# A change to a kernel

A Trainium2 kernel in Tile for eight cores. Each change is traced through the code before it is run; then its result is given, and at the end why.

## The inputs

From the reference program:

~~~python
D_MODEL = 1024
BATCH = 1
SEQ = 512
DEPTH = 2
GRID_W = 64
CTX_LEN = 256
HEAD_DIM = 64
MIX_W = D_MODEL
POOL_W = MIX_W // 4
POOL_WINDOWS = (2, 4, 8, 16)
POOL_GW = POOL_W // len(POOL_WINDOWS)
ATT_W = MIX_W // 2
ATT_HEADS = ATT_W // HEAD_DIM
ATT_KV_HEADS = max(1, ATT_HEADS // 4)
ATT_GROUP = ATT_HEADS // ATT_KV_HEADS
ATT_KV_W = ATT_KV_HEADS * HEAD_DIM
WINDOW = 128
ATT_BLOCK = 128
HG_VW = MIX_W - POOL_W - ATT_W
HG_HEADS = HG_VW // HEAD_DIM
HG_DK = HEAD_DIM
HG_DV = HEAD_DIM
HG_KW = HG_HEADS * HG_DK
HG_CHUNK = 64
IN_SIZES = (POOL_W, ATT_W, ATT_KV_W, ATT_KV_W, HG_KW, HG_KW, HG_KW, HG_VW, HG_VW)
IN_W = sum(IN_SIZES)
D_FF = 4 * D_MODEL
ROPE_BASE = 10000.0
EPS = 1e-6
NEG_BIG = -1e30
kernel_name = "hybrid_pool_swa_hgrn2_prefix_dit"
_drawn_inputs = setup_float32
def setup_float32(seed: int = 0) -> dict:
    key = jax.random.key(0)
    ks = jax.random.split(key, 20)
    nrm = lambda k, shape, s: jax.random.normal(k, shape, jnp.float32) * s
    return {
        'x': nrm(ks[0], (BATCH, SEQ, D_MODEL), 1.0),
        'c': nrm(ks[1], (BATCH, D_MODEL), 1.0),
        'ctx': nrm(ks[2], (BATCH, CTX_LEN, D_MODEL), 1.0),
        'c_ctx': nrm(ks[3], (D_MODEL,), 1.0),
        'w_ada': nrm(ks[4], (DEPTH, D_MODEL, 6 * D_MODEL), D_MODEL ** -0.5),
        'b_ada': nrm(ks[5], (DEPTH, 6 * D_MODEL), 0.02),
        'norm1_w': 1.0 + nrm(ks[6], (DEPTH, D_MODEL), 0.1),
        'w_in': nrm(ks[7], (DEPTH, D_MODEL, IN_W), D_MODEL ** -0.5),
        'pool_w': nrm(ks[8], (DEPTH, len(POOL_WINDOWS), POOL_GW, POOL_GW), POOL_GW ** -0.5),
        'pool_scale': 1.0 + nrm(ks[9], (DEPTH, POOL_W), 0.1),
        'attn_sink': nrm(ks[10], (DEPTH, ATT_HEADS), 0.5),
        'hg_lower': nrm(ks[11], (DEPTH, 2, HG_KW), 0.5),
        'hg_norm_w': 1.0 + nrm(ks[12], (DEPTH, HG_DV), 0.1),
        'w_out': nrm(ks[13], (DEPTH, MIX_W, D_MODEL), MIX_W ** -0.5),
        'norm2_w': 1.0 + nrm(ks[14], (DEPTH, D_MODEL), 0.1),
        'w_mlp1': nrm(ks[15], (DEPTH, D_MODEL, D_FF), D_MODEL ** -0.5),
        'w_mlp2': nrm(ks[16], (DEPTH, D_FF, D_MODEL), D_FF ** -0.5),
        'final_norm_w': 1.0 + nrm(ks[17], (D_MODEL,), 0.1),
    }
def setup_float32(seed=0):
    import zlib
    import numpy as np
    out = dict(_drawn_inputs(seed))
    spreads = {}
    factors = {'attn_sink': 8.0, 'hg_lower': 8.0}
    for name, (base, spread) in spreads.items():
        noise = np.random.default_rng([zlib.crc32(name.encode()), seed]).standard_normal(out[name].shape)
        drawn = base * np.exp(spread * noise) if base else spread * noise
        out[name] = __import__('jax').numpy.asarray(drawn.astype(out[name].dtype))
    for name, factor in factors.items():
        out[name] = (out[name] * factor).astype(out[name].dtype)
    return out
def setup_inputs():
    return {k: jnp.asarray(v).astype(jnp.bfloat16) for k, v in setup_float32(0).items()}
~~~

## The kernel

This version passes the check below.

~~~python
from concourse import mybir, bass
import numpy as np
import ml_dtypes
AF = mybir.ActivationFunctionType
ALU = mybir.AluOpType
AX = mybir.AxisListType
BF = mybir.dt.bfloat16
F32 = mybir.dt.float32
U16 = mybir.dt.uint16
G8 = [list(range(8))]
ALL = ("core_a", "core_b", "hbm")
EPS = 1e-6
CH = 32
BIG = 1e36
def input_shard_spec():
    return {
        "x": (None, ALL, None),
        "ctx": (None, ALL, None),
        "w_ada": (None, None, ALL),
        "b_ada": (None, ALL),
        "w_mlp1": (None, None, ALL),
        "w_mlp2": (None, ALL, None),
        "attn_sink": (None, ALL),
        "hg_lower": (None, None, ("core_a", "core_b")),
        "pool_scale": (None, ALL),
    }
def _bf16_consts():
    parts = {}
    i = np.arange(128)
    parts["avg"] = np.full((128, 128), 1.0 / 128)
    parts["mprev"] = np.where(i[None, :] >= i[:, None], 0.0, -1e30)
    parts["mnext"] = np.where(i[None, :] <= i[:, None], 0.0, -1e30)
    rot = np.zeros((128, 128))
    for o in range(128):
        if o % 32 < 16:
            rot[o + 16, o] = -1.0
        else:
            rot[o - 16, o] = 1.0
    parts["rot"] = rot
    sel = np.zeros((128, 4, 64))
    for t in range(4):
        for p in range(128):
            sel[p, t, t * 16 + p % 16] = 1.0
    parts["sel"] = sel.reshape(128, 256)
    parts["ones64"] = np.full((128, 32), 1.0 / 64)
    vm = np.zeros((128, 4, 32))
    for p in range(128):
        vm[p, p // 32, :] = 1.0
    parts["vmask"] = vm.reshape(128, 128)
    n = 512
    inv = 10000.0 ** (-np.arange(0, 32, 2, dtype=np.float64) / 32)
    pos = np.arange(n)
    ar = (pos // 64)[None, :] * inv[:, None]
    ac = (pos % 64)[None, :] * inv[:, None]
    ang = np.concatenate([ar, ar, ac, ac], 0)
    sc = np.concatenate([np.full(64, 0.125), np.ones(64)])[:, None]
    parts["cos"] = np.concatenate([np.cos(ang)] * 2, 0) * sc
    parts["sin"] = np.concatenate([np.sin(ang)] * 2, 0) * sc
    off, o, arrs = {}, 0, []
    for k, v in parts.items():
        off[k] = (o, v.shape[1])
        o += v.shape[1]
        arrs.append(v)
    return np.concatenate(arrs, 1).astype(ml_dtypes.bfloat16), off
def _f32_consts():
    mf = np.zeros((128, 128), np.float32)
    mb = np.zeros((128, 128), np.float32)
    hf = np.zeros((128, 8), np.float32)
    for t in range(128):
        mid = t // CH * CH + CH // 2
        if t >= mid:
            mf[mid:t + 1, t] = 1.0
            mb[mid:t, t] = -1.0
        else:
            mf[t + 1:mid, t] = -1.0
            mb[t:mid, t] = 1.0
        hf[t, t // (CH // 2)] = 1.0
    return np.concatenate([mf, mb, hf], 1)
def _mask_consts():
    s = np.arange(128)[:, None]
    t = np.arange(128)[None, :]
    same = s // CH == t // CH
    return np.stack([same & (s <= t), same & (s >= t)], 1).astype(np.uint16).reshape(128, 256)
def _bands():
    out = np.zeros((4, 128, 5, 128))
    s = np.arange(128)[:, None]
    t = np.arange(128)[None, :]
    for g, w in enumerate((2, 4, 8, 16)):
        h = w // 2
        eye = (s == t)
        inw = (s >= t - h) & (s < t + h)
        out[g, :, 0] = inw / w - eye
        cf = np.minimum(t + h, 1 << 30) - np.maximum(t - h, 0)
        out[g, :, 1] = inw / cf - eye
        cl = np.minimum(t + h, 128) - (t - h)
        out[g, :, 2] = inw / cl - eye
        out[g, :, 3] = ((s - 128 >= t - h) & (s - 128 < t + h)) / w
        out[g, :, 4] = ((s + 128 >= t - h) & (s + 128 < t + h)) / w
    return out.reshape(4, 128, 640).astype(ml_dtypes.bfloat16)
def kernel(tc, ins, outs):
    nc = tc.nc
    act, dve, pool_e, pe = nc.scalar, nc.vector, nc.gpsimd, nc.tensor
    pid = nc.sync.partition_id()
    act.preload_act_table_set("natural_log_exp_and_others")
    with tc.sbuf_pool(name="sb", bufs=1) as sb, tc.psum_pool(name="ps", bufs=1) as ps:
        cnt = [0]
        inlayer = [None]
        def T(shape, dt=BF, name="t", tag=None, bufs=None):
            cnt[0] += 1
            if tag is None:
                if inlayer[0] is None:
                    tag = "%s_%d" % (name, cnt[0])
                else:
                    base = name if name != "t" else "%s_%s_%s" % (name, "x".join(map(str, shape)), "f" if dt == F32 else "b")
                    n = inlayer[0].get(base, 0)
                    inlayer[0][base] = n + 1
                    tag = "%s_%d" % (base, n)
            return sb.tile(shape, dt, name=tag if inlayer[0] is None else "%s_%d" % (name, cnt[0]), tag=tag, bufs=bufs)
        def P1():
            return ps.tile([128, 512], F32, name="p1", tag="p1", bufs=2)
        def P2():
            return ps.tile([128, 1024], F32, name="p2", tag="p2", bufs=2)
        junk = ps.tile([128, 512], F32, name="junk", tag="junk", bufs=1)
        def dep(a, b):
            tc.add_manual_dep(a.ins, b.ins.name, mybir.DependencyInfo(mybir.DependencyClass.Sync, mybir.DependencyReason.DATA), reason="paced")
        def warm(n, after, src=None):
            with tc.high_priority(offset=-3000):
                for _ in range(n):
                    r = cb[:, 0:512] if src is None else src
                    m = pe.matmul(junk[:, 0:r.shape[1]], lhsT=ident, rhs=r, start=True, stop=True)
                    dep(m, after)
        gate_inst = [None]
        def ld(out, in_):
            i = nc.sync.dma_start(out=out, in_=in_)
            if gate_inst[0] is not None:
                dep(i, gate_inst[0])
        wada0 = T([128, 8, 768], name="wada", tag="wada")
        def ld_wada(w, l, j):
            ld(w[:, :, j * 256:(j + 1) * 256], ins["w_ada"][l, :, j * 256:(j + 1) * 256].rearrange("(k p) c -> p k c", p=128))
        ld_wada(wada0, 0, 0)
        Vc = T([16, 128])
        ld(Vc[0:8], ins["c"][0, :].rearrange("(k p) -> k p", p=128))
        ld(Vc[8:16], ins["c_ctx"][:].rearrange("(k p) -> k p", p=128))
        id_d = nc.inline_tensor(np.eye(128).astype(ml_dtypes.bfloat16), name="idc")
        idt = T([128, 128])
        ld(idt[:], id_d[:, :])
        ident = idt[:]
        xb = T([96, 1024], name="xb", tag="gm")
        ld(xb[0:64], ins["x"][0])
        ld(xb[64:96], ins["ctx"][0])
        ld_wada(wada0, 0, 1)
        ld_wada(wada0, 0, 2)
        cbn, off = _bf16_consts()
        cb_d = nc.inline_tensor(cbn, name="cbc")
        cb = T([128, cbn.shape[1]])
        def C(n):
            return cb[:, off[n][0]:off[n][0] + off[n][1]]
        wada = [wada0]
        Vn = T([44, 128])
        ld(Vn[0:12], ins["b_ada"][:, :].rearrange("l (j p) -> (l j) p", p=128))
        ld(Vn[12:28], ins["norm1_w"][:, :].rearrange("l (j p) -> (l j) p", p=128))
        ld(Vn[28:44], ins["norm2_w"][:, :].rearrange("l (j p) -> (l j) p", p=128))
        VT = T([128, 44], F32)
        def load_ada1():
            w = T([128, 8, 768], name="wada", tag="wada")
            for j in range(3):
                ld_wada(w, 1, j)
            wada.append(w)
        Wqk, Wn, Wg, Wo, W1, W2 = [], [], [], [], [], []
        sinkT, plw, vecs_in = [], [], []
        def col(l, o, n):
            return ins["w_in"][l][:, bass.ds(o, n)].rearrange("(k p) c -> p k c", p=128)
        def load_qk(l):
            a = T([128, 8, 128], name="wqk", tag="wqk")
            ld(a[:, :, 0:64], col(l, pid * 64 + 256, 64))
            ld(a[:, :, 64:128], col(l, (pid // 4) * 64 + 768, 64))
            Wqk.append(a)
        def load_in(l):
            wi = ins["w_in"][l]
            if l == 1:
                load_qk(l)
            b = T([128, 8, 352], name="wn", tag="wn")
            for i, (o, n) in enumerate(((1024, 64), (1280, 64), (1536, 64))):
                ld(b[:, :, i * 64:(i + 1) * 64], col(l, (pid // 2) * 64 + o, 64))
            ld(b[:, :, 192:224], col(l, pid * 32 + 1792, 32))
            ld(b[:, :, 224:288], col(l, (pid // 4) * 64 + 896, 64))
            ld(b[:, :, 288:352], col(l, (pid // 2) * 64, 64))
            Wn.append(b)
        def load_g(l):
            wi = ins["w_in"][l]
            g = T([128, 8, 256], name="wg", tag="wg")
            ld(g[:], wi[:, 2048:2304].rearrange("(k p) c -> p k c", p=128))
            Wg.append(g)
            s = T([128, 1])
            ld(s[:], ins["attn_sink"][l:l + 1, :].to_broadcast([128, 1]))
            pw = T([64, 32])
            ld(pw[:], ins["pool_w"][l, bass.ds(pid // 2, 1), :, bass.ds((pid % 2) * 32, 32)].rearrange("g c d -> (g c) d"))
            sc = T([32, 1])
            ld(sc[:], ins["pool_scale"][l, :].rearrange("(p o) -> p o", o=1))
            h = T([128, 1])
            for i in range(2):
                ld(h[i * 64:(i + 1) * 64], ins["hg_norm_w"][l, :].rearrange("(p o) -> p o", o=1))
            f = T([128, 4], F32, tag="vec%d" % l)
            vecs_in.append((sc, h))
            sinkT.append((f, s))
            plw.append(pw)
        def prep(l, after):
            sc, h = vecs_in[l]
            f = sinkT[l][0]
            dep(dve.tensor_copy(f[0:32, 2:3], sc[:]), after)
            dep(dve.tensor_copy(f[:, 3:4], h[:]), after)
        def load_out(l):
            o = T([128, 8, 1024], name="wo", tag="wo")
            wo = ins["w_out"][l]
            ld(o[0:64], wo[256:768, :].rearrange("(r p) c -> p r c", p=64))
            ld(o[64:96], wo[768:1024, :].rearrange("(r p) c -> p r c", p=32))
            ld(o[96:128], wo[0:256, :].rearrange("(r p) c -> p r c", p=32))
            Wo.append(o)
        def load_mlp(l):
            a = T([128, 8, 512], name="w1", tag="w1")
            ld(a[:], ins["w_mlp1"][l].rearrange("(k p) c -> p k c", p=128))
            b = T([128, 4, 1024], name="w2", tag="w2")
            ld(b[:], ins["w_mlp2"][l].rearrange("(k p) c -> p k c", p=128))
            W1.append(a), W2.append(b)
        cf = T([128, 264], F32)
        cf_d = nc.inline_tensor(_f32_consts(), name="cfc")
        mk = T([128, 2, 128], U16)
        mk_d = nc.inline_tensor(_mask_consts(), name="mkc")
        bd = T([128, 5, 128])
        bd_d = nc.inline_tensor(_bands(), name="bdc")
        hl = T([128, 2, 2, 64])
        def load_consts():
            ld(cb[:], cb_d[:, :])
            ld(cf[:], cf_d[:, :])
            ld(mk[:].rearrange("p a b -> p (a b)"), mk_d[:, :])
            ld(bd[:].rearrange("p a b -> p (a b)"), bd_d[bass.ds(pid // 2, 1), :, :].rearrange("g p f -> (g p) f"))
            ld(hl[:].rearrange("p a b c -> p (a b c)"), ins["hg_lower"][:, :, :].rearrange("a b c -> (a b c)")[None, :].to_broadcast([128, 256]))
        load_qk(0)
        AT = T([128, 2, 6, 128], name="AT")
        pool_e.memset(AT[:], 0.0)
        mallT = [T([128, 8, 12], name="mall") for _ in range(2)]
        hTl = [T([128, 8, 512], name="hTl") for _ in range(2)]
        hTc = [T([128, 8, 256], name="hTc") for _ in range(2)]
        mix = [T([128, 8, 96], name="mix"), T([128, 8, 64], name="mix")]
        rsl = [T([128, 4, 1024], name="rsl")] * 2
        rsc = T([128, 2, 1024], name="rsc")
        fin = hTl[0]
        shared = [t[:] for t in mallT + hTl + hTc + mix + [rsl[0], rsc]]
        with tc.collective(replica_groups=G8, shared_outs=shared, sems=28) as cc:
            sems = list(cc.sems)
            def bcast(dst, src, **kw):
                s = sems.pop()
                inc = cc.remote_dma_broadcast_einops(dst, src, remote_sem=s, **kw)
                return lambda: cc.wait_inc(s, inc, acquire=[dst])
            def AG(dst, src):
                return bcast(dst, src, repeat="R p f -> S p R f")
            def AGT2(dst, src):
                ws = [bcast(dst[:, 4 * i:4 * i + 4].rearrange("p k (r t) -> p k r t", r=8), src[:, 4 * i:4 * i + 4], repeat="R p k t -> S p k R t") for i in range(2)]
                return lambda: [w() for w in ws]
            def AGT(dst, src):
                return bcast(dst[:].rearrange("p k (r t) -> p k r t", r=8), src[:], repeat="R p k t -> S p k R t")
            def sigm(r, z, tmp):
                act.activation(tmp, z, AF.Exp, scale=-1.0)
                act.activation(tmp, tmp, AF.Ln, bias=1.0)
                act.activation(r, tmp, AF.Exp, scale=-1.0)
            cz = T([128, 16], F32)
            ct = T([128, 16], F32)
            sil = T([128, 2, 8])
            vp = P1()
            pe.matmul(vp[:, 0:16], lhsT=Vc[:], rhs=ident[0:16, 0:16], start=True, stop=True)
            dve.tensor_scalar(cz[:], vp[:, 0:16], -43.0, None, ALU.max)
            sigm(ct[:], cz[:], ct[:])
            dve.tensor_tensor(sil[:].rearrange("p a b -> p (a b)"), cz[:], ct[:], ALU.mult)
            def vecs():
                vp = P1()
                pe.matmul(vp[:, 0:44], lhsT=Vn[:], rhs=ident[0:44, 0:44], start=True, stop=True)
                dve.tensor_copy(VT[:], vp[:, 0:44])
            bT = [VT[:, 0:6], VT[:, 6:12]]
            nw = [[VT[:, 12 + 8 * l:20 + 8 * l], VT[:, 28 + 8 * l:36 + 8 * l]] for l in range(2)]
            def ada_mm(l, p, js):
                for j in js:
                    for k in range(8):
                        pe.matmul(p[:, j * 2:(j + 1) * 2], lhsT=wada[l][:, k, j * 128:(j + 1) * 128], rhs=sil[:, :, k], start=(k == 0), stop=(k == 7))
            def ada(l, p=None):
                if p is None:
                    p = P1()
                    ada_mm(l, p, range(6))
                m = T([128, 6, 2], name="mT")
                r = dve.tensor_tensor(m[:], p[:, 0:12].rearrange("p (j c) -> p j c", c=2), bT[l][:, :, None].to_broadcast([128, 6, 2]), ALU.add)
                w = AG(mallT[l][:], m[:].rearrange("p j c -> p (j c)"))
                return w, r
            def ada_post(l):
                m = mallT[l][:].rearrange("p r (j c) -> p (r j) c", c=2)
                r = {}
                for i in range(2):
                    A = T([128, 8, 2], F32)
                    B = T([128, 8, 2], F32)
                    dve.scalar_tensor_tensor(A[:], m[:, (3 * i + 1) * 8:(3 * i + 2) * 8, :], 1.0, nw[l][i][:, :, None].to_broadcast([128, 8, 2]), ALU.add, ALU.mult)
                    dve.tensor_copy(B[:], m[:, 3 * i * 8:(3 * i + 1) * 8, :])
                    r["A%d" % i], r["B%d" % i] = A, B
                return r
            def ada_gate(l, r, i):
                m = mallT[l][:].rearrange("p r (j c) -> p (r j) c", c=2)
                sec = m[:, (3 * i + 2) * 8:(3 * i + 3) * 8, :]
                gm = T([128, 8, 96], name="gm", tag="gm")
                pool_e.tensor_copy(gm[:, :, 0:64], sec[:, :, 0:1].to_broadcast([128, 8, 64]))
                pool_e.tensor_copy(gm[:, :, 64:96], sec[:, :, 1:2].to_broadcast([128, 8, 32]))
                g = T([96, 1024], name="gate", tag="gate%d" % i)
                for hf in range(2):
                    p = P1()
                    for k in range(4):
                        pe.matmul(p[0:96, k * 128:(k + 1) * 128], lhsT=gm[:, hf * 4 + k, :], rhs=ident, start=True, stop=True)
                    act.copy(g[:, hf * 512:(hf + 1) * 512], p[0:96])
                r["G%d" % i] = g
            gate_mm = [None]
            xr = T([96, 1024], F32, name="xr")
            xn = T([96, 1024], name="xn")
            st = T([96, 8], F32, name="st")
            epst = T([128, 1], F32)
            dve.memset(epst[:], EPS)
            def sqsum(a, b, hf):
                cs = slice(hf * 512, (hf + 1) * 512)
                act.activation(xn[a:b, cs], xr[a:b, cs], AF.Square, scale=1.0 / 32, accum_out=st[a:b, hf:hf + 1])
            def rstd_fin(a, b):
                dve.tensor_tensor(st[a:b, 2:3], st[a:b, 0:1], st[a:b, 1:2], ALU.add)
                act.activation(st[a:b, 3:4], st[a:b, 2:3], AF.Ln, bias=epst[a:b])
                act.activation(st[a:b, 4:5], st[a:b, 3:4], AF.Exp, scale=-0.5)
            def xnorm(a, b):
                for hf in range(2):
                    cs = slice(hf * 512, (hf + 1) * 512)
                    dve.tensor_scalar(xn[a:b, cs], xr[a:b, cs], st[a:b, 4:5], None, ALU.mult)
            def modT(a, b, A, B, c):
                n = b - a
                p = P1()
                h = T([128, 8, n], name="hown")
                for k in range(8):
                    pe.matmul(p[:, k * n:(k + 1) * n], lhsT=xn[a:b, k * 128:(k + 1) * 128], rhs=ident[a:b, a:b], start=True, stop=True)
                pv = p[:, 0:8 * n].rearrange("p (k t) -> p k t", k=8)
                if A is None:
                    act.copy(h[:], pv)
                    return h
                hm_ = T([128, 8, n], name="hmod", tag="hmod%d" % n)
                dve.tensor_tensor(hm_[:], pv, A[:, :, c:c + 1].to_broadcast([128, 8, n]), ALU.mult)
                dve.tensor_tensor(h[:], hm_[:], B[:, :, c:c + 1].to_broadcast([128, 8, n]), ALU.add)
                return h
            def resid(p, a, b, G):
                for hf in range(2):
                    cs = slice(hf * 512, (hf + 1) * 512)
                    ty = T([96, 512], F32, name="ty", tag="ty%d" % hf)
                    dve.tensor_tensor(ty[a:b], p[hf][a:b, :], G[a:b, cs], ALU.mult)
                    dve.tensor_tensor(xr[a:b, cs], xr[a:b, cs], ty[a:b], ALU.add)
                    sqsum(a, b, hf)
            act.activation(xn[:], xb[:], AF.Square, scale=1.0 / 32, accum_out=st[:, 0:1])
            act.activation(st[:, 3:4], st[:, 0:1], AF.Ln, bias=epst[0:96])
            act.activation(st[:, 4:5], st[:, 3:4], AF.Exp, scale=-0.5)
            for hf in range(2):
                cs = slice(hf * 512, (hf + 1) * 512)
                dve.tensor_scalar(xn[:, cs], xb[:, cs], st[:, 4:5], None, ALU.mult)
            vecs()
            adp = P1()
            ada_mm(0, adp, range(4))
            dve.tensor_copy(xr[:], xb[:])
            raw_l = modT(0, 64, None, None, 0)
            wl = AGT(hTl[0], raw_l)
            raw_c = modT(64, 96, None, None, 1)
            wc = AGT(hTc[0], raw_c)
            ada_mm(0, adp, range(4, 6))
            w, gate_inst[0] = ada(0, adp)
            warm(11, gate_inst[0], wada[0][:, 0, 0:512])
            load_in(0)
            load_consts()
            load_g(0)
            gate_inst[0] = None
            w()
            mods = [ada_post(0), None]
            md = mods[0]
            wl()
            wc()
            for k in range(8):
                dve.tensor_scalar(hTl[0][:, k, :], hTl[0][:, k, :], md["A0"][:, k, 0:1], md["B0"][:, k, 0:1], ALU.mult, ALU.add)
            for k in range(8):
                dve.tensor_scalar(hTc[0][:, k, :], hTc[0][:, k, :], md["A0"][:, k, 1:2], md["B0"][:, k, 1:2], ALU.mult, ALU.add)
            own_l = T([128, 8, 64])
            own_c = T([128, 8, 32])
            for o, rw, c in ((own_l, raw_l, 0), (own_c, raw_c, 1)):
                n = 64 if c == 0 else 32
                pool_e.tensor_tensor(o[:], rw[:], md["A0"][:, :, c:c + 1].to_broadcast([128, 8, n]), ALU.mult)
                pool_e.tensor_tensor(o[:], o[:], md["B0"][:, :, c:c + 1].to_broadcast([128, 8, n]), ALU.add)
            for l in range(2):
                inlayer[0] = {}
                ctxq = l == 0
                nt = 96 if ctxq else 64
                md = mods[l]
                def gates():
                    gp = P1()
                    for m in range(2):
                        for k in range(8):
                            pe.matmul(gp[:, m * 96:m * 96 + 64], lhsT=Wg[l][:, k, m * 128:(m + 1) * 128], rhs=own_l[:, k, :], start=(k == 0), stop=(k == 7))
                        if ctxq:
                            for k in range(8):
                                pe.matmul(gp[:, m * 96 + 64:m * 96 + 96], lhsT=Wg[l][:, k, m * 128:(m + 1) * 128], rhs=own_c[:, k, :], start=(k == 0), stop=(k == 7))
                    gz = T([128, 2, nt], F32, name="gz")
                    gr = T([128, 2, nt], F32, name="gr")
                    gs = T([128, 8, nt], name="gs")
                    dve.tensor_scalar(gz[:], gp[:, 0:192].rearrange("p (m t) -> p m t", m=2)[:, :, 0:nt], -43.0, None, ALU.max)
                    sigm(gr[:], gz[:], gr[:])
                    dve.scalar_tensor_tensor(gz[:], gz[:], sinkT[l][0][:, 3:4], gr[:], ALU.mult, ALU.mult)
                    for r in range(8):
                        q = (r % 4) * 32
                        pool_e.tensor_copy(gs[64:96, r, :], gz[q:q + 32, r // 4, :])
                    ada_gate(l, md, 0)
                    ada_gate(l, md, 1)
                    return gs
                if l == 1:
                    prep(1, gate_mm[0])
                    gs = gates()
                    wl()
                HL, HC = hTl[0], hTc[0]
                qkl = P1()
                for k in range(8):
                    first_mm = pe.matmul(qkl[:], lhsT=Wqk[l][:, k, :], rhs=HL[:, k, :], start=(k == 0), stop=(k == 7))
                    if k == 0:
                        gate_inst[0] = first_mm
                sv, inlayer[0] = inlayer[0], None
                if l == 0:
                    load_out(0)
                load_mlp(l)
                if l == 0:
                    load_ada1()
                gate_inst[0] = None
                inlayer[0] = sv
                qb = T([128, 512], name="qb")
                qbi = act.copy(qb[:], qkl[:])
                rp = P1()
                pe.matmul(rp[:], lhsT=C("rot"), rhs=qb[:], start=True, stop=True)
                t1 = T([128, 512])
                t2 = T([128, 512])
                dve.tensor_tensor(t1[:], qb[:], C("cos"), ALU.mult)
                dve.tensor_tensor(t2[:], rp[:], C("sin"), ALU.mult)
                qT = T([64, 512], name="qT")
                kT = T([64, 512], name="kT")
                dve.tensor_tensor(qT[:], t1[0:64], t2[0:64], ALU.add)
                dve.tensor_tensor(kT[:], t1[64:128], t2[64:128], ALU.add)
                zc = T([128, 6, 192], F32, name="zc", tag="x8")
                nat = T([128, 6, 160], name="nat")
                def proj_pair(g):
                    p = P2()
                    for i in range(2):
                        ti = 2 * g + i
                        for k in range(8):
                            if ti < 2:
                                lh = HC[:, k, ti * 128:(ti + 1) * 128]
                            else:
                                lh = HL[:, k, (ti - 2) * 128:(ti - 1) * 128]
                            pe.matmul(p[:, i * 512:i * 512 + 352], lhsT=lh, rhs=Wn[l][:, k, :], start=(k == 0), stop=(k == 7))
                    pv = p[:].rearrange("p (t c) -> p t c", t=2)
                    sl = slice(2 * g, 2 * g + 2)
                    dve.tensor_scalar(zc[:, sl, :], pv[:, :, 0:192], -43.0, None, ALU.max)
                    act.copy(nat[:, sl, :], pv[:, :, 192:352])
                sg = T([128, 6, 192], F32, name="sg", tag="x4b")
                tmp = T([128, 6, 192], F32, name="tmp", tag="x4c")
                hq = T([128, 6, 64], name="hq")
                kk = T([128, 6, 128], name="kk")
                qt = T([128, 6, 2, 64], name="qt")
                kt = T([128, 6, 2, 64], name="kt")
                vb = T([128, 6, 4, 32], name="vb")
                ZT = T([128, 6, 2, 128], name="ZT")
                Hs = T([128, 48], F32, name="Hs")
                U = T([128, 32, 24], F32, name="U", tag="x2")
                if l == 1:
                    gg = T([128, 6, 128], F32, name="gg")
                    lb = T([128, 2, 64], F32)
                    oml = T([128, 2, 64], F32)
                    dep(dve.tensor_tensor(lb[:], hl[:, 1], hl[:, 0], ALU.subtract), qbi)
                    dve.tensor_scalar(lb[:], lb[:], -43.0, None, ALU.max)
                    sigm(lb[:], lb[:], oml[:])
                    dve.tensor_scalar(oml[:], lb[:], -1.0, 1.0, ALU.mult, ALU.add)
                gsgn = -1.0 if l == 0 else 1.0
                rslot = {0: 0, 1: 16, 2: 8}
                last_k = [None]
                def hg_group(g):
                    sl = slice(2 * g, 2 * g + 2)
                    act.activation(tmp[:, sl], zc[:, sl], AF.Exp, scale=-1.0)
                    act.activation(tmp[:, sl], tmp[:, sl], AF.Ln, bias=1.0)
                    warm(2, act.activation(sg[:, sl], tmp[:, sl], AF.Exp, scale=-1.0))
                    dve.tensor_tensor(hq[:, sl], zc[:, sl, 0:64], sg[:, sl, 0:64], ALU.mult)
                    if l == 0:
                        dve.tensor_scalar(kk[:, sl], sg[:, sl, 64:192], -1.0, 1.0, ALU.mult, ALU.add)
                        gsrc = tmp[:, sl, 64:192]
                    else:
                        fv = sg[:, sl, 64:192]
                        bc = lambda a: a[:].rearrange("p a b -> p (a b)")[:, None, :].to_broadcast([128, 2, 128])
                        dve.tensor_tensor(fv, fv, bc(oml), ALU.mult)
                        dve.tensor_tensor(fv, fv, bc(lb), ALU.add)
                        dve.tensor_scalar(kk[:, sl], fv, -1.0, 1.0, ALU.mult, ALU.add)
                        act.activation(gg[:, sl], fv, AF.Ln)
                        gsrc = gg[:, sl]
                    pool_e.tensor_tensor(vb[:, sl], nat[:, sl, None, 0:32].to_broadcast([128, 2, 4, 32]), C("vmask").rearrange("p (c v) -> p c v", c=4)[:, None, :, :].to_broadcast([128, 2, 4, 32]), ALU.mult)
                    ep = P1()
                    epv = ep[:, 0:256].rearrange("p (d t c) -> p d t c", d=2, t=2)
                    for d in range(2):
                        pe.matmul(ep[:, d * 128:(d + 1) * 128], lhsT=cf[:, d * 128:(d + 1) * 128], rhs=gsrc[:, :, d * 64:(d + 1) * 64], start=True, stop=True)
                    for i in range(2):
                        pe.matmul(ep[:, 256 + i * 8:256 + (i + 1) * 8], lhsT=gsrc[:, i, :], rhs=cf[:, 256:264], start=True, stop=True)
                    eq = T([128, 2, 2, 64], F32, name="eq", tag="eq", bufs=2)
                    ek = T([128, 2, 2, 64], F32, name="ek", tag="ek", bufs=2)
                    act.activation(ek[:], epv.rearrange("p d t c -> p t d c"), AF.Exp, scale=-gsgn)
                    act.activation(eq[:], epv.rearrange("p d t c -> p t d c"), AF.Exp, scale=gsgn)
                    ki = dve.scalar_tensor_tensor(kt[:, sl].rearrange("p t d c -> p (t d c)"), ek[:].rearrange("p t d c -> p (t d c)"), BIG, kk[:, sl].rearrange("p t c -> p (t c)"), ALU.min, ALU.mult)
                    warm(2, ki)
                    last_k[0] = ki
                    for d in range(2):
                        dve.scalar_tensor_tensor(qt[:, sl, d, :], eq[:, :, d, :], BIG, hq[:, sl, :], ALU.min, ALU.mult)
                    up = P1()
                    for i in range(2):
                        pe.matmul(up[:, i * 128:(i + 1) * 128], lhsT=kt[:, 2 * g + i].rearrange("p d c -> p (d c)"), rhs=vb[:, 2 * g + i].rearrange("p c v -> p (c v)"), start=True, stop=True)
                    rs_ = rslot[g]
                    dve.tensor_copy(Hs[0:64, 16 * g:16 * g + 16], ep[0:64, 256:272])
                    dve.tensor_copy(Hs[64:128, 2 * rs_:2 * rs_ + 16], ep[64:128, 256:272][:, ::-1])
                    uv = up[:, 0:256].rearrange("p (c v) -> p v c", v=32)
                    act.copy(U[0:64, :, 8 * g:8 * g + 8], uv[0:64])
                    act.copy(U[64:128, :, rs_:rs_ + 8], uv[64:128][:, :, ::-1])
                    if ctxq or g > 0:
                        zp = P1()
                        for i in range(2):
                            pe.matmul(zp[:, i * 256:i * 256 + 128], lhsT=qt[:, 2 * g + i].rearrange("p d c -> p (d c)"), rhs=ident, start=True, stop=True)
                            pe.matmul(zp[:, i * 256 + 128:i * 256 + 256], lhsT=kt[:, 2 * g + i].rearrange("p d c -> p (d c)"), rhs=ident, start=True, stop=True)
                        act.copy(ZT[:, sl].rearrange("p t a b -> p (t a b)"), zp[:])
                        aps = [P1(), P1()]
                        for i in range(2):
                            for d in range(2):
                                r = slice(d * 64, d * 64 + 64)
                                pe.matmul(aps[d][:, i * 128:(i + 1) * 128], lhsT=ZT[r, 2 * g + i, 1, :], rhs=ZT[r, 2 * g + i, 0, :], start=True, stop=True)
                        for d in range(2):
                            dve.copy_predicated(AT[:, d, sl], mk[:, None, d, :].to_broadcast([128, 2, 128]), aps[d][:, 0:256].rearrange("p (t s) -> p t s", t=2))
                def qk_ctx():
                    qkc = P1()
                    for k in range(8):
                        pe.matmul(qkc[:, 0:256], lhsT=Wqk[l][:, k, :], rhs=HC[:, k, :], start=(k == 0), stop=(k == 7))
                    kcT = T([64, 256], name="kcT")
                    dve.tensor_copy(kcT[:], qkc[64:128, 0:256])
                    qcT = None
                    if ctxq:
                        qcT = T([64, 256], name="qcT")
                        dve.tensor_scalar(qcT[:], qkc[0:64, 0:256], 0.125, None, ALU.mult)
                    return kcT, qcT
                msrc = T([128, 8, nt], name="msrc")
                hm = T([128, 8], F32)
                sinkf, sinkb = sinkT[l]
                def att(i, qsrc, blocks, dst):
                    n = len(blocks)
                    w_ = n * 128
                    sp = P2()
                    for j, (ka, m, va) in enumerate(blocks):
                        o = sp[:, j * 128:(j + 1) * 128]
                        pe.matmul(o, lhsT=qsrc, rhs=ka, start=True, stop=m is None)
                        if m is not None:
                            pe.matmul(o, lhsT=ident, rhs=m, start=False, stop=True)
                    pe.matmul(sp[:, w_:w_ + 1], lhsT=C("avg"), rhs=sinkb[:], start=True, stop=True)
                    warm(1, dve.reduce_max(hm[:, i:i + 1], sp[:, 0:w_ + 1], axis=AX.X, negate=True))
                    den = T([128, 2], F32)
                    PW = T([128, 648], name="PW", tag="PW", bufs=3)
                    PT_ = T([128, 640], name="PT", tag="PT", bufs=2)
                    act.activation(PW[:, 0:w_ + 1], sp[:, 0:w_ + 1], AF.Exp, bias=hm[:, i:i + 1], accum_out=den[:, 0:1])
                    warm(1, dve.reciprocal(den[:, 1:2], den[:, 0:1]))
                    dve.tensor_scalar(PW[:, 0:w_], PW[:, 0:w_], den[:, 1:2], None, ALU.mult)
                    tp = ps.tile([128, 512], F32, name="pt", tag="pt", bufs=1)
                    tb = tp[:, 0:320].bitcast(BF)
                    for j in range(n):
                        pe.transpose(tb[:, j * 128:(j + 1) * 128], PW[:, j * 128:(j + 1) * 128], ident)
                    if i % 2:
                        act.copy(PT_[:, 0:w_], tb[:, 0:w_])
                    else:
                        dve.tensor_copy(PT_[:, 0:w_], tb[:, 0:w_])
                    op_ = P1()
                    for j, (ka, m, va) in enumerate(blocks):
                        pe.matmul(op_[0:64, 0:128], lhsT=va, rhs=PT_[:, j * 128:(j + 1) * 128], start=(j == 0), stop=(j == n - 1))
                    return dve.tensor_copy(dst, op_[0:64, 0:128].rearrange("p (s t) -> p s t", t=dst.shape[2]))
                def att_lat(t):
                    bl = list(cblk)
                    if t > 0:
                        bl.append((kT[:, (t - 1) * 128:t * 128], C("mprev"), nat[:, 2 + t - 1, 32:96]))
                    bl.append((kT[:, t * 128:(t + 1) * 128], None, nat[:, 2 + t, 32:96]))
                    if t < 3:
                        bl.append((kT[:, (t + 1) * 128:(t + 2) * 128], C("mnext"), nat[:, 2 + t + 1, 32:96]))
                    att(t, qT[:, t * 128:(t + 1) * 128], bl, msrc[0:64, 2 * t:2 * t + 2, 0:64])
                def hg_out(tiles, cs):
                    op = P1()
                    for n, ti in enumerate(tiles):
                        o = op[0:32, n * 128:(n + 1) * 128]
                        va = nat[:, ti, 0:32]
                        pe.matmul(o, lhsT=va, rhs=AT[:, 0, ti, :], start=True, stop=False)
                        pe.matmul(o, lhsT=va, rhs=AT[:, 1, ti, :], start=False, stop=False)
                        for c in range(4):
                            pe.matmul(op[0:32, n * 128 + c * 32:n * 128 + (c + 1) * 32], lhsT=ST[:, ti * 4 + c, :], rhs=ZT[:, ti, 0, c * 32:(c + 1) * 32], start=False, stop=(c == 3))
                    act.copy(msrc[64:96, :, cs], op[0:32, 0:len(tiles) * 128].rearrange("p (s t) -> p s t", s=8))
                def pool_mix(tiles, cs):
                    dp = P1()
                    last = len(tiles) - 1
                    N = len(tiles) * 128
                    for n, ti in enumerate(tiles):
                        o = dp[0:64, n * 128:(n + 1) * 128]
                        dk = 1 if n == 0 else (2 if n == last else 0)
                        seq = [(ti, dk)]
                        if n > 0:
                            seq.append((ti - 1, 3))
                        if n < last:
                            seq.append((ti + 1, 4))
                        for i, (s, k) in enumerate(seq):
                            pe.matmul(o, lhsT=nat[:, s, 96:160], rhs=bd[:, k, :], start=(i == 0), stop=(i == len(seq) - 1))
                    dT = T([64, N])
                    act.copy(dT[:], dp[0:64, 0:N])
                    yp = P1()
                    pe.matmul(yp[0:32, 0:N], lhsT=plw[l][:], rhs=dT[:], start=True, stop=True)
                    dve.tensor_scalar(msrc[96:128, :, cs], yp[0:32, 0:N].rearrange("p (s t) -> p s t", s=8), sinkf[0:32, 2:3], None, ALU.mult)
                proj_pair(1)
                hg_group(1)
                proj_pair(2)
                hg_group(2)
                if l == 1:
                    wc()
                proj_pair(0)
                kcT, qcT = qk_ctx()
                cblk = [(kcT[:, j * 128:(j + 1) * 128], None, nat[:, j, 32:96]) for j in range(2)]
                hg_group(0)
                if l == 0:
                    prep(l, last_k[0])
                    gs = gates()
                att_lat(0)
                att_lat(1)
                Fs = T([128, 24], F32)
                dve.memset(Fs[:], 0.0)
                dve.tensor_tensor(Fs[:, 0:23], Hs[:, 1:47:2], Hs[:, 2:48:2], ALU.add)
                FF = T([128, 32, 24], F32, name="FF", tag="x4")
                act.activation(FF[:], Fs[:, None, :].to_broadcast([128, 32, 24]), AF.Exp, scale=gsgn)
                dve.memset(FF[:, :, 23:24], 0.0)
                S0 = T([128, 32, 24])
                dve.tensor_tensor_scan(S0[:].rearrange("p v c -> p (v c)"), U[:].rearrange("p v c -> p (v c)"), FF[:].rearrange("p v c -> p (v c)"), 0.0, ALU.add, ALU.mult)
                ST = T([128, 24, 32])
                pool_e.memset(ST[:, 0:8], 0.0)
                dve.tensor_copy(ST[0:64, 1:24].rearrange("p c v -> p v c"), S0[0:64, :, 0:23])
                dve.tensor_copy(ST[64:128, 0:7].rearrange("p c v -> p v c"), S0[64:128, :, 0:7][:, :, ::-1])
                dve.tensor_copy(ST[64:128, 8:24].rearrange("p c v -> p v c"), S0[64:128, :, 7:23][:, :, ::-1])
                pool_mix(range(2, 6), slice(0, 64))
                att_lat(2)
                if ctxq:
                    pool_mix(range(2), slice(64, 96))
                att_lat(3)
                hg_out(range(2, 6), slice(0, 64))
                if ctxq:
                    for t in range(2):
                        if t == 1:
                            hg_out(range(2), slice(64, 96))
                        att(4 + t, qcT[:, t * 128:(t + 1) * 128], cblk, msrc[0:64, 4 * t:4 * t + 4, 64:96])
                wm = bcast(mix[l][:], msrc[:], rearrange="R P S F -> S P R F")
                if l == 0:
                    sv, inlayer[0] = inlayer[0], None
                    load_in(1)
                    load_g(1)
                    inlayer[0] = sv
                    w, _ = ada(1)
                wm()
                if l == 1:
                    fnw = T([64, 1024], name="fnw", tag="x4")
                    ld(fnw[:], ins["final_norm_w"][:][None, :].to_broadcast([64, 1024]))
                MX = mix[l]
                h8 = slice(64, 96)
                sq = T([128, 8, nt], name="sq")
                warm(3, dve.tensor_tensor(sq[h8], MX[h8], MX[h8], ALU.mult))
                mp = P1()
                sqv = sq[h8].rearrange("p (h e) t -> p h e t", e=2)
                for e in range(2):
                    pe.matmul(mp[h8, 0:4 * nt], lhsT=C("ones64")[h8], rhs=sqv[:, :, e, :], start=(e == 0), stop=(e == 1))
                rs = T([128, 4, nt], F32, name="rs")
                act.activation(rs[h8], mp[h8, 0:4 * nt].rearrange("p (h t) -> p h t", h=4), AF.Ln, bias=epst[h8])
                rb = T([128, 4, nt], name="rb")
                warm(2, act.activation(rb[h8], rs[h8], AF.Exp, scale=-0.5))
                g4 = gs[h8].rearrange("p (h e) t -> p h e t", e=2)
                mg = T([128, 8, nt], name="mg")
                dve.tensor_tensor(mg[h8], MX[h8], gs[h8], ALU.mult)
                dve.tensor_tensor(MX[h8].rearrange("p (h e) t -> p h e t", e=2), mg[h8].rearrange("p (h e) t -> p h e t", e=2), rb[h8, :, None, :].to_broadcast([32, 4, 2, nt]), ALU.mult)
                yp = [P1(), P1()]
                for hf in range(2):
                    for r in range(8):
                        pe.matmul(yp[hf][0:nt, :], lhsT=MX[:, r, :], rhs=Wo[l][:, r, hf * 512:(hf + 1) * 512], start=(r == 0), stop=(r == 7))
                resid(yp, 0, nt, md["G0"])
                rstd_fin(0, nt)
                xnorm(0, nt)
                own2 = modT(0, 64, md["A1"], md["B1"], 0)
                wl = AGT2(hTl[1], own2)
                if ctxq:
                    own2c = modT(64, 96, md["A1"], md["B1"], 1)
                    wc = AGT(hTc[1], own2c)
                    w()
                    mods[1] = ada_post(1)
                def mlp1(H, n, nsl):
                    N = 8 * n
                    hid = T([128, 4, nsl, 8, 16], name="hid", tag="x4b" if nsl == 4 else "hidc")
                    pts = [P2(), P2()] if nsl == 4 else None
                    if nsl == 4:
                        for kh in range(2):
                            for ft in range(4):
                                if kh == 1 and ft == 3:
                                    gate_mm[0] = mm
                                for k in range(4 * kh, 4 * kh + 4):
                                    mm = pe.matmul(pts[ft // 2][:, ft % 2 * 512:ft % 2 * 512 + 512], lhsT=W1[l][:, k, ft * 128:(ft + 1) * 128], rhs=H[:, k, :], start=(k == 0), stop=(k == 7))
                                    if k == 4 and ft == 0 and l == 0:
                                        gate_inst[0] = mm
                                        load_out(1)
                                        gate_inst[0] = None
                    for ft in range(4):
                        if nsl == 4:
                            p = pts[ft // 2][:, ft % 2 * 512:ft % 2 * 512 + 512]
                        else:
                            p = P1()[:, 0:N]
                            for k in range(8):
                                pe.matmul(p, lhsT=W1[l][:, k, ft * 128:(ft + 1) * 128], rhs=H[:, k, :], start=(k == 0), stop=(k == 7))
                        rl = T([128, N], name="rl", tag="rl%d" % N, bufs=2)
                        act.activation(rl[:], p, AF.Relu)
                        rv = rl[:].rearrange("p (r t a) -> p t r a", r=8, a=16)
                        dve.tensor_tensor(hid[:, ft], rv, rv, ALU.mult)
                    return hid
                def mlp2(hid, nsl, dst):
                    src = T([128, nsl, 1024], name="rssrc", tag="x8" if nsl == 4 else "x4")
                    ws = []
                    for t in range(nsl):
                        pp = P2() if nsl == 2 else None
                        for hf in range(2):
                            p = P1()[:] if nsl == 4 else pp[:, hf * 512:(hf + 1) * 512]
                            for ft in range(4):
                                pe.matmul(p, lhsT=hid[:, ft, t].rearrange("p r a -> p (r a)"), rhs=W2[l][:, ft, hf * 512:(hf + 1) * 512], start=(ft == 0), stop=(ft == 3))
                            if nsl == 4:
                                if hf == 0:
                                    act.copy(src[:, t, 0:512], p)
                                else:
                                    dve.tensor_copy(src[:, t, 512:1024], p)
                        if nsl == 2:
                            act.copy(src[:, t], pp[:])
                        ws.append(bcast(dst[:, t, :], src[:, t, :], rearrange="R (S a) c -> S (R a) c"))
                    return ws
                def rs_add(ws, dst, a, b, G):
                    n = b - a
                    for wt in ws:
                        wt()
                    p = [P1(), P1()]
                    for hf in range(2):
                        for t in range(len(ws)):
                            so = off["sel"][0] + t * 64
                            pe.matmul(p[hf][a:b, :], lhsT=cb[:, so:so + n], rhs=dst[:, t, hf * 512:(hf + 1) * 512], start=(t == 0), stop=(t == len(ws) - 1))
                    resid(p, a, b, G)
                    rstd_fin(a, b)
                wl()
                hid = mlp1(hTl[1], 64, 4)
                ws = mlp2(hid, 4, rsl[l])
                if ctxq:
                    wc()
                    hidc = mlp1(hTc[1], 32, 2)
                    rs_add(ws, rsl[l], 0, 64, md["G1"])
                    wsc = mlp2(hidc, 2, rsc)
                    xnorm(0, 64)
                    m1 = mods[1]
                    own_l = modT(0, 64, m1["A0"], m1["B0"], 0)
                    wl = AGT(hTl[0], own_l)
                    rs_add(wsc, rsc, 64, 96, md["G1"])
                    xnorm(64, 96)
                    own_c = modT(64, 96, m1["A0"], m1["B0"], 1)
                    wc = AGT(hTc[0], own_c)
                else:
                    rs_add(ws, rsl[l], 0, 64, md["G1"])
            inlayer[0] = None
            fo = T([128, 512], name="fo")
            for i in range(2):
                cs = slice(i * 512, (i + 1) * 512)
                hsl = slice(i * 64, (i + 1) * 64)
                dve.scalar_tensor_tensor(fo[hsl], xr[0:64, cs], st[0:64, 4:5], fnw[:, cs], ALU.mult, ALU.mult)
                wf = AG(fin[hsl], fo[hsl])
                wf()
                nc.sync.dma_start(out=outs[0][0][:, cs].rearrange("(r p) c -> p r c", p=64), in_=fin[hsl])
~~~

## The check

Each version is built for the chip and then run in the instruction-level simulator with its race detector on. The run must end, and the outputs must be finite and agree with the reference within bounds. A version can fail by a data race, a semaphore race, a deadlock, NaN or inf, wrong values, a read of memory that it has not written, or a refusal by the build. The simulator fills memory that was never written with NaN and refuses most reads of bytes that still belong to an earlier tile. Tile gives a tile its slot at its first write; tiles of one tag take their slots in the order in which the code first writes them, while other ready work may be reordered; a deadlock over slots is found when the kernel is built.

## Change 1, to the kernel above

~~~diff
--- before.py
+++ after.py
@@ -386,12 +386,14 @@
                 n = 64 if c == 0 else 32
                 pool_e.tensor_tensor(o[:], rw[:], md["A0"][:, :, c:c + 1].to_broadcast([128, 8, n]), ALU.mult)
                 pool_e.tensor_tensor(o[:], o[:], md["B0"][:, :, c:c + 1].to_broadcast([128, 8, n]), ALU.add)
+            nextl = {}
             for l in range(2):
-                inlayer[0] = {}
+                inlayer[0] = nextl
+                nextl = {}
                 ctxq = l == 0
                 nt = 96 if ctxq else 64
                 md = mods[l]
-                def gates():
+                def gates(l=l, md=md, nt=nt, ctxq=ctxq):
                     gp = P1()
                     for m in range(2):
                         for k in range(8):
@@ -408,12 +410,9 @@
                     for r in range(8):
                         q = (r % 4) * 32
                         pool_e.tensor_copy(gs[64:96, r, :], gz[q:q + 32, r // 4, :])
-                    ada_gate(l, md, 0)
-                    ada_gate(l, md, 1)
                     return gs
                 if l == 1:
-                    prep(1, gate_mm[0])
-                    gs = gates()
+                    gs = gs_next
                     wl()
                 HL, HC = hTl[0], hTc[0]
                 qkl = P1()
@@ -534,7 +533,7 @@
                         for d in range(2):
                             dve.copy_predicated(AT[:, d, sl], mk[:, None, d, :].to_broadcast([128, 2, 128]), aps[d][:, 0:256].rearrange("p (t s) -> p t s", t=2))
                 def qk_ctx():
-                    qkc = P1()
+                    qkc = P2()
                     for k in range(8):
                         pe.matmul(qkc[:, 0:256], lhsT=Wqk[l][:, k, :], rhs=HC[:, k, :], start=(k == 0), stop=(k == 7))
                     kcT = T([64, 256], name="kcT")
@@ -572,10 +571,9 @@
                         act.copy(PT_[:, 0:w_], tb[:, 0:w_])
                     else:
                         dve.tensor_copy(PT_[:, 0:w_], tb[:, 0:w_])
-                    op_ = P1()
                     for j, (ka, m, va) in enumerate(blocks):
-                        pe.matmul(op_[0:64, 0:128], lhsT=va, rhs=PT_[:, j * 128:(j + 1) * 128], start=(j == 0), stop=(j == n - 1))
-                    return dve.tensor_copy(dst, op_[0:64, 0:128].rearrange("p (s t) -> p s t", t=dst.shape[2]))
+                        pe.matmul(tp[0:64, 384:512], lhsT=va, rhs=PT_[:, j * 128:(j + 1) * 128], start=(j == 0), stop=(j == n - 1))
+                    return dve.tensor_copy(dst, tp[0:64, 384:512].rearrange("p (s t) -> p s t", t=dst.shape[2]))
                 def att_lat(t):
                     bl = list(cblk)
                     if t > 0:
@@ -623,9 +621,14 @@
                 kcT, qcT = qk_ctx()
                 cblk = [(kcT[:, j * 128:(j + 1) * 128], None, nat[:, j, 32:96]) for j in range(2)]
                 hg_group(0)
+                if l == 1:
+                    ada_gate(1, md, 0)
+                    ada_gate(1, md, 1)
                 if l == 0:
                     prep(l, last_k[0])
                     gs = gates()
+                    ada_gate(0, md, 0)
+                    ada_gate(0, md, 1)
                 att_lat(0)
                 att_lat(1)
                 Fs = T([128, 24], F32)
@@ -761,6 +764,10 @@
                     m1 = mods[1]
                     own_l = modT(0, 64, m1["A0"], m1["B0"], 0)
                     wl = AGT(hTl[0], own_l)
+                    prep(1, gate_mm[0])
+                    sv, inlayer[0] = inlayer[0], nextl
+                    gs_next = gates(1, m1, 64, False)
+                    inlayer[0] = sv
                     rs_add(wsc, rsc, 64, 96, md["G1"])
                     xnorm(64, 96)
                     own_c = modT(64, 96, m1["A0"], m1["B0"], 1)
~~~

### Trace

**1. The diff, in order.**
- `nextl`: the tag counter dict of layer 1 is now created during layer 0.
- `gates(l=l, md=md, nt=nt, ctxq=ctxq)`: four values become default arguments, and both `ada_gate` calls leave the body.
- In layer 1, `prep` and `gates()` are replaced by `gs = gs_next`.
- `qk_ctx`: `qkc` moves from tag `p1` to tag `p2`.
- `att`: `op_` (tag `p1`) disappears, and the output goes to `tp[0:64, 384:512]` (tag `pt`, one buffer).
- After `hg_group(0)`: `ada_gate` is called in both layers (tags `gm`, `gate0`, `gate1`, `p1`).
- After the layer-0 `wl = AGT(hTl[0], own_l)`: `prep(1, ...)` and `gates(1, m1, 64, False)` run under `nextl`.

**2. Tag counters.** On trip l=0, `inlayer[0] = nextl` takes dict A, and `nextl = {}` makes dict B. Late in l=0 the counter is set to B, and `gates` calls `T` with names gz, gr and gs. That gives tags `gz_0`, `gr_0` and `gs_0`, and B counts one each. `inlayer[0] = sv` restores A. On trip l=1, B becomes the counter. No later code in layer 1 asks for gz, gr or gs, and `gates` makes no tile of the default name "t". So every other layer-1 tag keeps the number it had before. SBUF does not grow.

**3. Does the early `gs_0` overwrite a live tile?** Layer 0's `gs` is last read by `dve.tensor_tensor(mg[h8], MX[h8], gs[h8], ALU.mult)`, which is traced before `yp`, `resid` and the MLP. Layer 1's tile of that tag is first written after those lines, and its slot waits for that reader's release. `gz_0` and `gr_0` were finished in layer 0's own `gates`. Between the new writes and layer 1's `mg`, no tile takes these tags. The layer-1 read gets the new tile through `gs = gs_next`.

**4. Names inside the early `gates`.** `Wg[1]` and `sinkT[1]` must exist: `load_g(1)` runs in layer 0 after `wm` is issued and appends both, along with `vecs_in[1]`. `own_l` is a free variable of the enclosing function, and `own_l = modT(0, 64, m1["A0"], m1["B0"], 0)` has just rebound it, so the layer-1 activations are read. `own_c` still holds layer 0's tile, but `ctxq` is False and it is not touched. `gs` is local to `gates`. `prep(1, gate_mm[0])` needs a non-None gate: `mlp1(hTl[1], 64, 4)` in layer 0 set it at kh=1, ft=3. It is the same instruction that the old call used. `prep` writes columns 2 and 3 of `f`; column 3 for l=1 is read by the `scalar_tensor_tensor` that follows, so the writer precedes the reader.

**5. Does the PSUM read in `gates` touch unwritten columns?** With m=0 and 1 the writes cover columns 0:64 and 96:160. The read is `[:, :, 0:64]` of a 2×96 view, giving exactly those ranges. Columns 64:96 and 160:192 stay unread.

**6. Slot order at the new call.** Tag `p1` has two slots. The order is: the `modT` tile for `own_l`, `gp`, then the two tiles of `rs_add(wsc, ...)`. `gp` needs `Wg[1]`, whose `wg` slot is freed by layer 0's `gates`, and `own_l`. It is freed by the `gz` operation. Neither depends on `rs_add(wsc)`. The loads of `load_g(1)` were issued with `gate_inst[0]` None, ahead of `load_out(1)`, so nothing there waits on a later instruction. No cycle results.

**7. `ada_gate` moved in layer 1.** `md` is `mods[1]`. The first readers are `resid(yp, 0, nt, md["G0"])` and later `rs_add(..., md["G1"])`, both after the call. Slot `gate1` was last read by layer 0's `rs_add(wsc, rsc, 64, 96, md["G1"])`, earlier in the code. `mallT[1]` was filled by `ada(1)`, waited for by `w()`, and no broadcast writes it again. In layer 0 the two calls still follow `gates()` directly.

**8. `qkc` in `p2`.** The tile is two banks, [128, 1024] fp32, and the matmul covers columns 0:256 within the first bank. PSUM in total is p1 2 + p2 4 + junk 1 + pt 1 = 8 banks, unchanged. The preceding `p2` tile is `proj_pair(0)`, freed by its two evacuations. The next is `sp` of `att`. `qkc` is freed by the `kcT` and `qcT` copies, so the rotation advances.

**9. `att`: do the two uses of `tp` overlap?** The widest case, t=1 or 2, has 5 blocks, so `w_` is 640 bf16 values, or 1280 bytes: fp32 columns 0:320. The output at 384:512 is bytes 1536 to 2048. They share a bank but no bytes, and the end is exactly the bank end.

**10. Written-bits in that bank.** The Trainium skill's PSUM page says that a first matmul clears the bits of the whole 2 KiB bank over the quadrants it writes, and leaves the data. Here j=0 has `start=True` and clears quadrants 0 and 1, then j=1 to 4 accumulate in the same columns. Could a transpose fall between and clear the bits again? Each matmul reads `PT_`, which is written by one copy of `tb[:, 0:w_]`, which reads all the transposes. So all transposes precede j=0. The next `att` call's transposes use a new tile of a one-slot tag and wait for this tile's last reader. No foreign start lands inside the group.

**11. Bank conflict on `tp`.** The same page makes any two engines on one bank and quadrant at once an error. The chain is PE transposes, then the ACT copy (odd i) or DVE copy (even i), then PE matmuls needing `PT_`, then the DVE copy into `dst`. Each link is a true data dependency, so at no time do two engines hold the bank.

**12. Shapes and liveness.** For latent tiles `dst` is [64, 2, 64]: t=64, s=2, 128 columns. For context it is [64, 4, 32]: t=32, s=4, again 128. `tp` now lives until the `dst` copy; that copy needs only `PT_` and `va`, nothing from the next `att`, so the single slot serialises without deadlock.

**13. Collectives.** No broadcast, wait or shared destination is added or removed. `own_l` is read both by the broadcast and by `gates`, which is read against read. Semaphore use is unchanged.

**14. Weighing.** No fault was found. The riskiest new access is the accumulation in `tp[0:64, 384:512]` inside the transposes' bank; it is closed by `rhs=PT_[:, j * 128:(j + 1) * 128]`, which places the matmuls after the evacuation. The early `gates` is closed by the rebound `own_l` and the carried counter dict. The forecast is that this version passes.

Verdict before the run: it passes the check (chance of passing: 88 in 100).

### Result

The version passed the check.

## Why change 1 passed

A near version deadlocked:

~~~text
concourse.bass_interp.DeadlockException: Deadlock detected!
Tile gate_155_1312 (needed by I-1318, InstTensorCopy from kernel.py::313) is waiting for a slot of tag 'gate1' of pool 'sb' (bufs=1); all of that tag's slots are held by gate_84_628.
Tile p1_1327 (needed by I-1329, InstMatmult from kernel.py::749) is waiting for a slot of tag 'p1' (without tag= or offset=, a tile's tag is its name) of pool 'ps' (bufs=2); all of that tag's slots are held by p1_1313, p1_1319.
If the tiles on a line above must be live at the same time, raise bufs= for their tag or give some of them another tag.
[cut]
~~~

From that version to this one:

~~~diff
--- before.py
+++ after.py
@@ -411,6 +411,4 @@
                         q = (r % 4) * 32
                         pool_e.tensor_copy(gs[64:96, r, :], gz[q:q + 32, r // 4, :])
-                    ada_gate(l, md, 0)
-                    ada_gate(l, md, 1)
                     return gs
                 if l == 1:
@@ -624,7 +622,12 @@
                 cblk = [(kcT[:, j * 128:(j + 1) * 128], None, nat[:, j, 32:96]) for j in range(2)]
                 hg_group(0)
+                if l == 1:
+                    ada_gate(1, md, 0)
+                    ada_gate(1, md, 1)
                 if l == 0:
                     prep(l, last_k[0])
                     gs = gates()
+                    ada_gate(0, md, 0)
+                    ada_gate(0, md, 1)
                 att_lat(0)
                 att_lat(1)
~~~

The easiest place to break was the moment at which layer 1 writes its gate tiles. Tag `gate1` has one buffer, and layer 0's tile there is still needed by `rs_add(wsc, rsc, 64, 96, md["G1"])`.

In the near version `ada_gate(l, md, 1)` sat inside `gates()`, so the early `gates(1, m1, 64, False)` placed the write of the new tile ahead of that reader in the code. The message shows two waits of the cycle. `gate_155_1312` waits for the slot held by `gate_84_628`, and `p1_1327` waits while `p1_1313` and `p1_1319` hold both `p1` slots. Likely those two are the `hf` tiles of `ada_gate`, waiting for `act.copy(g[:, hf * 512:(hf + 1) * 512], p[0:96])`, and `p1_1327` is the first tile of the `rs_add` whose `resid` would release the old gate.

This version removes both calls from `gates()` and makes them after `hg_group(0)` in layer 1. By then the old gate's reader comes earlier in the code, and the new readers, `resid(yp, 0, nt, md["G0"])` and the later `rs_add` with `md["G1"]`, still follow. What stays early, `gates`, takes one `p1` tile that the `gz` operation frees.

The rule comes from the message: tiles that must be live at the same time need more `bufs` or other tags.

The trace in hindsight. Step 7 decided it: it names layer 0's `rs_add(wsc, rsc, 64, 96, md["G1"])` as the last reader of the old `gate1` and places it earlier in the code than the moved `ada_gate`. Step 6 closes the `p1` rotation for what remains early. Step 14 ranks `tp` as the riskiest access; the near run shows the gate slots were the place that actually broke.

Step 1 is false in "`prep(1, ...)` and `gates(1, m1, 64, False)` run under `nextl`": `prep(1, gate_mm[0])` stands before the switch, and makes no tile, so nothing follows from it.

The pass settles in the simulator the shared bank of `tp` and the early `gs_0`; on a chip both are not run.

To carry over. When a helper is called earlier, check each one-buffer tag that it writes against the last reader of the previous tile: if that reader comes later and needs PSUM slots which the helper holds meanwhile, the build finds a deadlock.
